# A change to a kernel

A Trainium2 kernel in raw Bass. Each change is traced through the code before it is run; then its result is given, and at the end why.

## The inputs

From the reference program:

~~~python
D_MODEL = 1024
BATCH = 1
SEQ = 1024
DEPTH = 1
DEC_BATCH = 1
DEC_SEQ = 32
PAST_LEN = 2048
CHUNK = 64
N_META = 16
D_LRU = 512
LRU_BLOCKS = 8
LRU_BLOCK = D_LRU // LRU_BLOCKS
CONV_W = 4
LRU_C = 8.0
MLSTM_HEADS = 4
MLSTM_HEAD_DIM = 128
D_MLSTM = MLSTM_HEADS * MLSTM_HEAD_DIM
D_MIX = D_LRU + D_MLSTM
D_IN = 2 * D_LRU + 4 * D_MLSTM + 2 * MLSTM_HEADS
PEER_HEADS = 8
PEER_KEYS = 128
PEER_EXPERTS = PEER_KEYS * PEER_KEYS
PEER_QDIM = 256
PEER_HALF = PEER_QDIM // 2
PEER_TOPK = 16
PEER_BLOCK = 128
EPS = 1e-6
kernel_name = 'hymba_rglru_mlstm_peer_stream_step'
~~~

The reference program's inputs, by name, type and shape:

~~~text
x_prompt: float32 [1, 1024, 1024]
x_sample: float32 [1, 32, 1024]
state_conv: float32 [1, 1, 3, 512]
state_lru: float32 [1, 1, 512]
state_mlstm_c: float32 [1, 1, 4, 128, 128]
state_mlstm_n: float32 [1, 1, 4, 128]
state_mlstm_m: float32 [1, 1, 4]
meta_tokens: float32 [16, 1024]
w_in: float32 [1, 1024, 3080]
b_gates: float32 [1, 8]
conv_w: float32 [1, 4, 512]
conv_b: float32 [1, 512]
lru_wa: float32 [1, 8, 64, 64]
lru_ba: float32 [1, 512]
lru_wx: float32 [1, 8, 64, 64]
lru_bx: float32 [1, 512]
lru_lambda: float32 [1, 512]
mlstm_norm: float32 [1, 512]
w_out: float32 [1, 1024, 1024]
norm_mix: float32 [1, 1024]
norm_ffn: float32 [1, 1024]
peer_wq: float32 [1, 1024, 2048]
peer_keys1: float32 [1, 128, 128]
peer_keys2: float32 [1, 128, 128]
peer_u: float32 [1, 16384, 1024]
peer_v: float32 [1, 16384, 1024]
norm_final: float32 [1024]
~~~

## The kernel

This version passes the check below. Parts that the changes do not touch are left out, as marked.

~~~python
import numpy as np
import concourse.bass as bass
from concourse import mybir
from contextlib import ExitStack
D_MODEL = 1024
SEQ = 1024
SAMPLE = 32
META = 16
D_LRU = 512
HEADS = 4
HEAD = 128
CONV_W = 4
D_IN = 2 * D_LRU + 4 * HEADS * HEAD + 2 * HEADS
PEER_HEADS = 8
TOPK = 16
P = 128
CM = D_MODEL // P
FT = D_LRU // P
BLOCKS = SEQ // P
EPS = 1e-6
GELU_CUBIC = 0.044715
GELU_SCALE = -2.0 * (2.0 / np.pi) ** 0.5
COPIES = P // SAMPLE
RING = 8
SETS = 8
LAG = TOPK + 2
GROUPS = P // SAMPLE
QUERY_SLOTS = 5
VECS = 5 * FT + CM
MASKED = -1.0e30
HEAD_TICKS = TOPK
BLOCK_TICKS = PEER_HEADS * HEAD_TICKS
QUERY_TICKS = 5
T_QUERY = 1
T_NORM, T_XT, T_XT_OUT = 30, 35, 36
PARTS = (0, 2, 4, 5)
WIDE_PARTS = (0, 2, 3, 5)
OUT_PARTS = WIDE_PARTS + tuple(7 + t for t in WIDE_PARTS)
T_XL, T_GATES, T_GL, T_Q, T_K, T_V, T_O = 37, 43, 45, 52, 59, 66, 73
T_CONV = 44
T_ROWS = 46
T_GELU = 51
T_LRU = 55
T_CHUNK = 74
T_OUT = 91
T_NORM2 = 105
T_QUERY0 = 110
T_MIXER = T_NORM
T_SAMPLE_Q = 30
MIXER_PACE = 5
MIXER_LEAD = 3
def spread(ap, axis, n):
    shape = list(ap.shape)
    shape[axis] = n
    return ap.to_broadcast(shape)
def is_count(v, number):
    return isinstance(v, int) and v == number
def program(nc, x_prompt, x_sample, meta, w_in, vecs, conv_w, b_gates, lru_wa, lru_wx, w_out, ffn_row, final_row,
            wq, keys, peer_u, peer_v, conv0, lru0, c0, m0, y_prompt, y_sample, conv_out, lru_out, c_out, m_out):
    fp32, u32 = mybir.dt.float32, mybir.dt.uint32
    ALU, ACT, AX = mybir.AluOpType, mybir.ActivationFunctionType, mybir.AxisListType
    ctx = ExitStack()
    with ctx:
        def sb(name, shape, dt=fp32):
            return ctx.enter_context(nc.sbuf_tensor(name, shape, dt))
        def sem(name):
            return ctx.enter_context(nc.semaphore(name))
        win = sb("win", [P, CM, D_IN])
        wout = sb("wout", [P, CM, D_MODEL])
        wa = sb("wa", [P, FT, P])
        wx = sb("wx", [P, FT, P])
        keysT = sb("keysT", [P, 2, P])
        ffn_bc = sb("ffn_bc", [P, D_MODEL])
        final_bc = sb("final_bc", [P, D_MODEL])
        vec = sb("vec", [P, VECS])
        cw = sb("cw", [P, FT, CONV_W])
        bg = sb("bg", [HEADS, 2])
        ident = sb("ident", [P, P])
        mask = sb("mask", [P, P])
        rep = sb("rep", [P, SAMPLE])
# ... lines 81 to 85 left out
        decay_c = sb("decay_c", [P, 2 * FT])
        sp_t = sb("sp_t", [P, 6, FT])
        ring = sb("ring", [P, RING, D_MODEL])
        idx = sb("idx", [P, PEER_HEADS * TOPK], u32)
        gate = sb("gate", [P, PEER_HEADS * TOPK])
        dots = sb("dots", [P, PEER_HEADS * TOPK])
        coef = sb("coef", [P, PEER_HEADS * TOPK])
        gl_a = sb("gl_a", [P, TOPK])
        gl_b = sb("gl_b", [P, TOPK])
        wv = sb("wv", [P, SETS, SAMPLE])
        idxv = sb("idxv", [P, P], u32)
        coefv = sb("coefv", [P, P])
        ef = sb("ef", [P, TOPK])
        takes = sb("takes", [P, GROUPS, P])
        h = sb("h", [P, D_MODEL])
        xn = sb("xn", [P, D_MODEL])
        xT = sb("xT", [P, CM, P])
        xl = sb("xl", [P, FT, CONV_W - 1 + P])
        G = sb("G", [P, FT, P])
# ... lines 105 to 109 left out
        C = sb("C", [P, HEADS, HEAD + 1])
# ... lines 111 to 116 left out
        stat = sb("stat", [P, 9])
# ... lines 118 to 144 left out
        BOTH = SAMPLE + META
        def wq_s(ft):
            return ring[:, ft % QUERY_SLOTS, :].rearrange("p (c t) -> p c t", c=CM)
        acc = ctx.enter_context(nc.psum_tensor("acc", [P, D_MODEL], fp32))
        xcur = ctx.enter_context(nc.psum_tensor("xcur", [P, D_MODEL], fp32))
        bank = [ctx.enter_context(nc.psum_tensor(f"bank{b}", [P, 512], fp32)) for b in range(4)]
        bA, bB, bC, bD = bank
        def by4(b):
            return b[:, :].rearrange("p (f t) -> p f t", f=FT)
        def pair(b):
            return b[:, 0:2 * (HEAD + 1)].rearrange("p (h e) -> p h e", h=2)
        s_small = sem("s_small")
        s_rows_bc = sem("s_rows_bc")
# ... lines 158 to 176 left out
        s_idx_ps, s_idxv, s_coef_ps, s_coefv, s_takes = sem("s_idx_ps"), sem("s_idxv"), sem("s_coef_ps"), sem("s_coefv"), sem("s_takes")
        s_acc_out, s_rstd_y, s_y = sem("s_acc_out"), sem("s_rstd_y"), sem("s_y")
# ... lines 179 to 185 left out
        s_kt_ps, s_kw, s_s_ps, s_p, s_num_ps, s_num, s_c_ps, s_c = (sem(f"s_{n}") for n in ("kt_ps", "kw", "s_ps", "p", "num_ps", "num", "c_ps", "c"))
        s_o_ps, s_o, s_o1, s_so, s_hsq, s_hrs, s_ym, s_ym_ps, s_ymT = (sem(f"s_{n}") for n in ("o_ps", "o", "o1", "so", "hsq", "hrs", "ym", "ym_ps", "ymT"))
        s_out_ps, s_h2, s_rstd2, s_xn2, s_x2_ps, s_x2 = (sem(f"s_{n}") for n in ("out_ps", "h2", "rstd2", "xn2", "x2_ps", "x2"))
        s_qp_ps, s_q2, s_score, s_topk, s_gmax, s_gate, s_sel = (sem(f"s_{n}") for n in ("qp_ps", "q2", "score", "topk", "gmax", "gate", "sel"))
        s_qs_tile, s_qrow, s_qs_ps, s_q2s, s_score_s = (sem(f"s_{n}") for n in ("qs_tile", "qrow", "qs_ps", "q2s", "score_s"))
        s_rows_ps, s_rowbuf = sem("s_rows_ps"), sem("s_rowbuf")
        s_pool_turn, s_dve_turn, s_sp_turn = sem("s_pool_turn"), sem("s_dve_turn"), sem("s_sp_turn")
        s_dve, s_act = sem("s_dve"), sem("s_act")
        def streams_before(b):
            return 0 if b is None else b + 1
        def experts_before(b):
            return 0 if b is None else b * P + SAMPLE
        def heads_before(b):
            return 0 if b is None else b * PEER_HEADS + SAMPLE // TOPK
        def n_experts(b):
            return SAMPLE if b is None else P
        def column(b, e):
            return P - SAMPLE + e if b is None else e
        def row_of(which, b, e):
            lead = 2 * SAMPLE + LAG
            if b is None:
                turns, place = 0, 2 * e + LAG + 1 if which else e if e < LAG else 2 * e - LAG
            elif which:
                turns, place = b * (2 * P // RING), lead + 2 * e + 1
                if is_count(b, BLOCKS - 1) and e >= P - LAG:
                    place = lead + e + P - LAG
            elif e >= LAG:
                turns, place = b * (2 * P // RING), lead + 2 * e - 2 * LAG
            else:
                turns, place = (b - 1) * (2 * P // RING), lead + 2 * (P - LAG) + 2 * e
            return place % RING, (turns + place // RING + 1) * 16
        def group_column(j):
            head, k, g = j // TOPK, j % TOPK // GROUPS, j % GROUPS
            return TOPK * head + GROUPS * g + k
        def spread_bank(tick):
            return bD if 64 <= tick < 72 else bC if 80 <= tick < 104 else bB
        def spread_of(b):
            return b[:, 0:GROUPS * TOPK].rearrange("p (g j) -> p g j", g=GROUPS)
        def picked_head(tick):
            head, off = divmod(tick - T_QUERY - 9, QUERY_TICKS)
            if off == 0 and 0 <= head < PEER_HEADS - 1:
                return head + 1
            return None
        def rows_count(name):
            return ("xl", "gates", "gl", "q", "k").index(name) + 1
        def projected(v):
            return 1 if is_count(v, 0) or is_count(v, 1) else v
        def tokens_of(v, n):
            return slice(SAMPLE, SAMPLE + n) if is_count(v, 1) else slice(0, n)
        def looped(v):
            return not isinstance(v, int)
        block = ctx.enter_context(nc.Block())
        @block.sync
        def _(sp):
            w_cols = w_in.rearrange("(c p) n -> p c n", p=P)
            def load_win(g):
                lo, hi = 512 * g, min(512 * g + 512, D_IN)
                sp.dma_start(win[:, :, lo:hi], w_cols[:, :, lo:hi]).then_inc(s_win[g], 16)
            def held():
                sp.sem_inc(s_sp_turn, 1)
            def load_wq(b, tiles):
                for ft in tiles:
                    if ft < 2:
                        sp.wait_ge(s_ym_ps, streams_before(b) + 1)
                    else:
                        sp.wait_ge(s_qp_ps, b * 16 + ft - 1)
                    held()
                    sp.dma_start(wq_buf[ft % 2][:, :, :], wq[ft]).then_inc(s_wq[ft % 2], 16)
            def store_states(stream, v, w):
                sp.wait_ge(s_lru, v + 1)
                sp.dma_start(conv_out[stream], xl[:, :, 0:CONV_W - 1]).then_inc(s_state_out, 16)
                sp.dma_start(lru_out[stream], hst[:, :]).then_inc(s_state_out, 16)
                sp.wait_ge(s_c, v + 1)
                sp.dma_start(c_out[stream], C[:, :, :]).then_inc(s_state_out, 16)
                sp.dma_start(m_out[stream], mst[:, :]).then_inc(s_state_out, 16)
            def store_y(b, dst):
                sp.wait_ge(s_y, streams_before(b) + 1)
                held()
                sp.dma_start(dst, xn[0:n_experts(b), :]).then_inc(s_y_out, 16)
            def load_x(b, block):
                sp.wait_ge(s_xcur, streams_before(b))
                held()
                sp.wait_ge(s_y_out, 16 * b)
                held()
                sp.dma_start(xn[:, :], block).then_inc(s_x, 16)
            sp.dma_start(xn[0:SAMPLE, :], x_sample).then_inc(s_x, 16)
            sp.dma_start(xn[SAMPLE:BOTH, :], meta).then_inc(s_x, 16)
            sp.dma_start(vec[:, :], vecs).then_inc(s_small, 16)
            sp.dma_start(cw[:, :, :], conv_w).then_inc(s_small, 16)
# ... lines 275 to 282 left out
            for half in range(2):
                lo = half * 64
                sp.dma_start(wa[lo:lo + 64, :, lo:lo + 64], lru_wa[half]).then_inc(s_blocks, 16)
                sp.dma_start(wx[lo:lo + 64, :, lo:lo + 64], lru_wx[half]).then_inc(s_blocks, 16)
            for g in (6, 1, 2, 3, 4, 5):
                load_win(g)
            sp.dma_start(ffn_bc[:, :], spread(ffn_row, 0, P)).then_inc(s_rows_bc, 16)
            sp.dma_start(final_bc[:, :], spread(final_row, 0, P)).then_inc(s_rows_bc, 16)
            sp.dma_start(wout[:, :, :], w_out.rearrange("(c p) n -> p c n", p=P)).then_inc(s_wout, 16)
            for ft in range(QUERY_SLOTS):
                sp.dma_start(wq_s(ft), wq[ft]).then_inc(s_wq_s[ft], 16)
            store_states(0, 0, 0)
            for ft in range(QUERY_SLOTS, 2 * PEER_HEADS):
                sp.wait_ge(s_qs_tile, ft - QUERY_SLOTS + 1)
                sp.dma_start(wq_s(ft), wq[ft]).then_inc(s_wq_s[ft % QUERY_SLOTS], 16)
            sp.wait_ge(s_lru, 2)
            sp.dma_start(xn[:, :], x_prompt[0:P, :]).then_inc(s_x, 16)
            load_wq(0, range(10))
            store_y(None, y_sample)
# ... lines 302 to 313 left out
        def _(pool):
            pool.memset(wa[:, :, :], 0.0).then_inc(s_zero, 1)
            pool.memset(wx[:, :, :], 0.0).then_inc(s_zero, 1)
            pool.memset(ident[:, :], 0.0).then_inc(s_pool, 1)
            pool.memset(mask[:, :], 0.0).then_inc(s_pool, 1)
            pool.memset(rep[:, :], 0.0).then_inc(s_pool, 1)
            pool.memset(ones4[:, :], 1.0).then_inc(s_const, 1)
            pool.memset(eps[:, :], EPS).then_inc(s_const, 1)
            pool.memset(vt[:, :, HEAD:HEAD + 1], 1.0).then_inc(s_const, 1)
            pool.iota(iota[:, :], pattern=[[1, TOPK]], base=0, channel_multiplier=0,
                      allow_small_or_imprecise_dtypes=True).then_inc(s_const, 1)
            pool.wait_ge(s_pool, 3)
            pool.affine_select(out=ident[:, :], in_=ident[:, :], compare_op=ALU.not_equal, fill=1.0, base=0,
                               pattern=[[-1, P]], channel_multiplier=1).then_inc(s_const, 1)
            pool.affine_select(out=mask[:, :], in_=mask[:, :], compare_op=ALU.is_ge, fill=MASKED, base=0,
                               pattern=[[1, P]], channel_multiplier=-1).then_inc(s_const, 1)
            for q in range(COPIES):
                pool.affine_select(out=rep[:, :], in_=rep[:, :], compare_op=ALU.not_equal, fill=1.0,
                                   base=-SAMPLE * q, pattern=[[-1, SAMPLE]], channel_multiplier=1).then_inc(s_pool, 1)
                pool.wait_ge(s_pool, 4 + q)
            U, V = 0, 1
            def gathers(order, held):
                for place, (which, b, e) in enumerate(order):
                    if which == U and e % TOPK == 0:
                        pool.wait_ge(s_sel, heads_before(b) + e // TOPK + 1)
                    if which == V and b is not None and e % TOPK == 0:
                        pool.wait_ge(s_idxv, b * PEER_HEADS + e // TOPK + 1)
                    old = order[place - RING] if place >= RING else held[place] if held else None
                    if old:
                        pool.wait_ge((s_dot, s_vsum)[old[0]], experts_before(old[1]) + old[2] + 1)
                    if b is None and which == U and e == QUERY_SLOTS:
                        pool.wait_ge(s_sel, SAMPLE // TOPK)
                        pool.wait_ge(s_k_ps, 2)
                    pool.sem_inc(s_pool_turn, 1)
                    slot, _ = row_of(which, b, e)
                    rows_at = idx[:, column(b, e):column(b, e) + 1]
                    if which == V and b is not None:
                        rows_at = idxv[:, group_column(e):group_column(e) + 1]
                    pool.indirect_dma_start(
                        out=ring[:, slot, :], out_offset=None, in_=(peer_u, peer_v)[which],
                        in_offset=bass.IndirectOffsetOnAxis(ap=rows_at, axis=0)).then_inc(s_row[slot], 16)
            def side_by_side(b, ticks):
                return [x for t in ticks for x in ((U, b, t), (V, b, t - LAG))]
            def over(b):
                last = (None, SAMPLE - LAG) if is_count(b, 0) else (b - 1, P - LAG)
                return [x for t in range(LAG) for x in ((U, b, t), (V, last[0], last[1] + t))]
            pool.wait_ge(s_qs_tile, 2 * PEER_HEADS)
            first = [(U, None, t) for t in range(LAG)] + side_by_side(None, range(LAG, SAMPLE))
            gathers(first + over(0), None)
            with pool.Fori(0, BLOCKS - 1) as b:
                gathers(side_by_side(b, range(LAG, P)) + over(b + 1), over(b)[-RING:])
            b = BLOCKS - 1
            gathers(side_by_side(b, range(LAG, P)) + [(V, b, j) for j in range(P - LAG, P)], over(b)[-RING:])
        @block.tensor
        def _(pe):
            def mm(out, lhsT, rhs, start=True, stop=True):
                return nc.tensor.matmul(out, lhsT, rhs, start=start, stop=stop)
            def project(out, lo, width, n):
                for c in range(CM):
                    last = mm(out, win[:, c, lo:lo + width], xT[:, c, 0:n], start=c == 0, stop=c == CM - 1)
                return last
            def project_rows(out, lo, width, n):
                for c in range(CM):
                    last = mm(out, xT[:, c, 0:n], win[:, c, lo:lo + width], start=c == 0, stop=c == CM - 1)
                last.then_inc(s_rows_ps, 1)
            def project_part(v, n, b, lo, part, name):
                if n == P:
                    return project(by4(b)[:, part, 0:n], lo + P * part, P, n)
                if part == 0 and v == 0:
                    project_rows(b[0:BOTH, :], lo, 512, BOTH)
                if part == FT - 1:
                    pe.wait_ge(s_rowbuf, rows_count(name))
                    mine = tokens_of(v, n)
                    for f in range(FT):
                        last = nc.tensor.transpose(by4(b)[:, f, 0:n], rowbuf[name][mine, P * f:P * f + P], ident[mine, mine])
                    return last
            def mixer(v, w, n, full, tick, b=None):
                if tick == T_XT:
                    if not is_count(v, 0):
                        pe.wait_ge(s_c, v)
                        pe.wait_ge(s_lru, v)
                    else:
                        pe.wait_ge(s_const, 6)
                    if looped(v):
                        pe.wait_ge(s_q2, (w - 1) * 16)
                    if full:
                        pe.wait_ge(s_xn, projected(v))
                        m = BOTH if is_count(v, 0) else n
                        for c in range(CM):
                            last = nc.tensor.transpose(by4(bank[2 + c // 4])[:, c % 4, 0:m], xn[0:m, c * P:(c + 1) * P], ident[0:m, 0:m])
                        last.then_inc(s_xt_ps, 1)
                if tick - T_XL in PARTS:
# ... lines 406 to 414 left out
                if tick == T_GATES:
                    pe.wait_ge(s_win[6], 16)
                    if b is not None:
                        pe.wait_ge(s_idxv, b * PEER_HEADS + PEER_HEADS)
                        pe.wait_ge(s_coefv, b * PEER_HEADS + 2)
                    if n == P:
                        project(bB[0:HEADS, 0:n], D_IN - 2 * HEADS, HEADS, n)
# ... lines 422 to 526 left out
                if tick == T_CHUNK + 10:
                    if b is not None:
                        pe.wait_ge(s_coefv, b * PEER_HEADS + 5)
                    pe.wait_ge(s_kw, v + 1)
                    pe.wait_ge(s_cols, v + 1)
# ... lines 532 to 540 left out
                if tick == T_OUT - 2:
                    pe.wait_ge(s_ym, w + 1)
                    pe.wait_ge(s_c, v + 1)
                    for f in range(HEADS):
                        last = nc.tensor.transpose(by4(bC)[:, f, 0:n], t1[0:n, f, :], ident[0:n, 0:n])
                    last.then_inc(s_ym_ps, 1)
                if tick - T_OUT in OUT_PARTS:
                    c = OUT_PARTS.index(tick - T_OUT)
                    if c == 0:
                        pe.wait_ge(s_wout, 16)
                        pe.wait_ge(s_ymT, w + 1)
                        pe.wait_ge(s_num, w + 1)
                        pe.wait_ge(s_lru, v + 1)
                    y = G[:, c, 0:n] if c < FT else xc[:, c - FT, 0:n]
                    for half in range(2):
                        last = mm(bank[half][0:n, :], y, wout[:, c, 512 * half:512 * half + 512], start=c == 0, stop=c == CM - 1)
                    if c == CM - 1:
                        last.then_inc(s_out_ps, 1)
                if tick == T_NORM2 + 3:
                    pe.wait_ge(s_xn2, w + 1)
                    if b is not None:
                        pe.wait_ge(s_coefv, b * PEER_HEADS + 6)
                    for c in range(CM):
                        last = nc.tensor.transpose(by4(bank[2 + c // 4])[:, c % 4, 0:n], xn[0:n, c * P:(c + 1) * P], ident[0:n, 0:n])
                    last.then_inc(s_x2_ps, 1)
            def query(b, head, step):
                half, part = divmod(step, 2)
                if not 0 <= step < 4:
                    return
                ft = 2 * head + half
                if part == 0:
                    if ft == 0:
                        pe.wait_ge(s_x2, streams_before(b) + 1)
                    if ft >= 2:
                        pe.wait_ge(s_q2, b * 16 + ft - 1)
                    pe.wait_ge(s_wq[half], b * 128 + 16 * head + 16)
                    for c in range(CM):
                        last = mm(bank[2 + half][:, 0:P], wq_buf[half][:, c, :], xT[:, c, :], start=c == 0, stop=c == CM - 1)
                    last.then_inc(s_qp_ps, 1)
                else:
                    if half == 0 and head >= 1:
                        pe.wait_ge(s_topk, heads_before(b) + head)
                    pe.wait_ge(s_q2, b * 16 + ft + 1)
                    mm(bA[:, P * half:P * half + P], q2[:, half, :], keysT[:, half, :]).then_inc(s_score, 1)
            def query_sample(tick):
                ft = tick - T_SAMPLE_Q
# ... lines 587 to 608 left out
            def take_up(b):
                n = n_experts(b)
                pe.wait_ge(s_h2, streams_before(b) + 1)
                if b is None:
                    pe.wait_ge(s_topk, 2)
                else:
                    pe.wait_ge(s_acc_out, streams_before(b))
                if b is None:
                    for half in range(2):
                        last = mm(acc[0:n, 512 * half:512 * half + 512], ident[0:n, 0:n], h[0:n, 512 * half:512 * half + 512], stop=False)
                else:
                    mm(acc[:, 0:512], ident[:, :], h[:, 0:512], stop=False)
                    for to, of in ((0, 64), (64, 0)):
                        last = mm(acc[to:to + 64, 512:1024], ident[:, of:of + 64], h[:, 512:1024], stop=False)
                last.then_inc(s_acc0, 1)
            def spread_rows(out, values, done):
                for g in range(GROUPS):
                    last = mm(spread_of(out)[:, g, :], takes[:, g, :], values)
                last.then_inc(done, 1)
            def spread_choice(b, head, tick):
                if is_count(b, 0) and head == 0:
                    pe.wait_ge(s_takes, 1)
                pe.wait_ge(s_sel, heads_before(b) + head + 1)
                if head == 0:
                    if not is_count(b, 0):
                        pe.wait_ge(s_coefv, (b - 1) * PEER_HEADS + PEER_HEADS - 1)
                elif tick > TOPK or not is_count(b, 0):
                    pe.wait_ge(s_coefv, b * PEER_HEADS + (tick - 1) // TOPK)
                spread_rows(bB, ef[:, :], s_idx_ps)
            def spread_coef(b, g, tick, more):
                pe.wait_ge(s_coef, heads_before(b) + g + 1)
                if spread_bank(tick) is bB:
                    seen = PEER_HEADS
                    if g == 0:
                        seen = 3
                    if g == 1:
                        seen = 6
                    if g == PEER_HEADS - 1 and not is_count(b, BLOCKS - 1):
                        seen = PEER_HEADS + 1
                    pe.wait_ge(s_idxv, b * PEER_HEADS + seen)
                if more:
                    if tick == 3 * TOPK + 1:
                        pe.wait_ge(s_mrow, b + 4)
                    if tick == 4 * TOPK + 1:
                        pe.wait_ge(s_q, b + 3)
                    if tick == 5 * TOPK + 1:
                        pe.wait_ge(s_p, b + 3)
                if g or not is_count(b, 0):
                    pe.wait_ge(s_coefv, b * PEER_HEADS + g)
                spread_rows(spread_bank(tick), coef[:, TOPK * g:TOPK * g + TOPK], s_coef_ps)
            def expert_sum(b, j):
                n = n_experts(b)
                slot, arrived = row_of(1, b, j)
                pe.wait_ge(s_row[slot], arrived)
                pe.wait_ge(s_wv, experts_before(b) + j + 1)
                final = j == n - 1 if b is None else j >= n - GROUPS
                for half in range(2):
                    lo = 0 if b is None else SAMPLE * ((j + GROUPS // 2 * half) % GROUPS)
                    last = mm(acc[lo:lo + SAMPLE, 512 * half:512 * half + 512], wv[:, j % SETS, :],
                              ring[:, slot, 512 * half:512 * half + 512], start=False, stop=final)
                last.then_inc(s_vsum, 1)
            def beside(b, tick, more):
                for head in range(1, PEER_HEADS):
                    query(b, head, tick - T_QUERY - QUERY_TICKS * (head - 1))
                head = picked_head(tick)
                if head is not None:
                    spread_choice(b, head, tick)
                if tick % TOPK == 1 and tick > TOPK:
                    spread_coef(b, tick // TOPK - 1, tick, more)
                if more:
                    mixer(b + 3, b + 2, P, True, tick, b)
                    query(b + 1, 0, tick - T_QUERY0)
                    if tick == T_QUERY0 + 9:
                        spread_choice(b + 1, 0, tick)
# ... lines 683 to 692 left out
                    mixer(2, 1, P, True, t)
                    query(0, 0, t - T_QUERY0)
                    if t == T_QUERY0 + 9:
                        spread_choice(0, 0, t)
            for tick in range(LAG):
                expert_sum(None, SAMPLE - LAG + tick)
                beside(0, tick, False)
            take_up(0)
            with pe.Fori(0, BLOCKS - 1) as b:
                for tick in range(LAG, BLOCK_TICKS):
                    expert_sum(b, tick - LAG)
                    beside(b, tick, True)
                for tick in range(LAG):
                    expert_sum(b, P - LAG + tick)
                    if tick == 1:
                        spread_coef(b, PEER_HEADS - 1, tick, False)
                    beside(b + 1, tick, False)
                take_up(b + 1)
            b = BLOCKS - 1
            for tick in range(LAG, BLOCK_TICKS):
                expert_sum(b, tick - LAG)
                beside(b, tick, False)
            for tick in range(LAG):
                expert_sum(b, P - LAG + tick)
                if tick == 1:
                    spread_coef(b, PEER_HEADS - 1, tick, False)
        @block.scalar
        def _(act):
            count = [0]
            def link(ins):
                count[0] += 1
                ins.then_inc(s_act, 1)
                act.wait_ge(s_act, count[0])
            def restart():
                act.sem_clear(s_act)
                count[0] = 0
            def a(out, in_, func, **kw):
                return nc.scalar.activation(out, in_, func, **kw)
            def rstd(n, col, width):
                link(a(stat[0:n, col + 1:col + 2], stat[0:n, col:col + 1], ACT.Ln, scale=1.0 / width, bias=eps[0:n, :]))
                return a(stat[0:n, col + 2:col + 3], stat[0:n, col + 1:col + 2], ACT.Exp, scale=-0.5)
            def logistic(t, bias):
                link(a(t, t, ACT.Ln, bias=bias))
                return a(t, t, ACT.Exp, scale=-1.0)
            def rows_out(b, width, name):
                act.wait_ge(s_rows_ps, rows_count(name))
                a(rowbuf[name][0:BOTH, :], b[0:BOTH, 0:width], ACT.Copy).then_inc(s_rowbuf, 1)
            def mixer(v, w, n, full, tick):
# ... lines 741 to 752 left out
                if full and tick == T_NORM:
                    act.wait_ge(s_x, 32 if is_count(v, 0) else 16 * v + 16)
                    junk = h[:, :] if n == P else t34[0:m, :, :].rearrange("p f t -> p (f t)")
                    if n == P:
# ... lines 757 to 759 left out
                    link(rstd(m, 0, D_MODEL))
                    a(xn[0:m, :], xn[0:m, :], ACT.Copy, scale=stat[0:m, 2:3]).then_inc(s_xn, 1)
                if full and tick == T_XT_OUT:
                    act.wait_ge(s_small, 64)
# ... lines 764 to 862 left out
            def weigh(hh, chosen):
                act.wait_ge(s_gmax, chosen)
                g = gate[:, TOPK * hh:TOPK * hh + TOPK]
                a(g, g, ACT.Exp, bias=gmax[:, hh:hh + 1], accum_out=gsum[:, hh:hh + 1]).then_inc(s_gate, 1)
            def query(b, head, step):
                half = (step - 1) // 2
                if step in (1, 3):
                    ft = 2 * head + half
                    act.wait_ge(s_qp_ps, b * 16 + ft + 1)
                    if ft >= 2:
                        act.wait_ge(s_score, b * 16 + ft - 1)
                    a(q2[:, half, :], bank[2 + half][:, 0:P], ACT.Copy).then_inc(s_q2, 1)
                if step == 7:
                    weigh(head, heads_before(b) + head + 1)
            def query_sample(tick):
                for group in range(2):
                    if tick == T_SAMPLE_Q + 8 * group + 8:
                        act.wait_ge(s_qs_tile, 8 * group + 8)
                        a(qrow_s, acc[:, 512 * group:512 * group + 256], ACT.Copy).then_inc(s_qrow, 1)
                    if tick == T_SAMPLE_Q + 8 * group + 10:
                        act.wait_ge(s_qs_ps, group + 1)
                        a(q2_s[:, :, :], acc[:, 512 * group + 256:512 * group + 512].rearrange("p (f t) -> p f t", f=2),
                          ACT.Copy).then_inc(s_q2s, 1)
                    if tick == T_SAMPLE_Q + 8 * group + 15:
                        weigh(PEER_HEADS - 2 + group, group + 1)
            def take_over(b):
                act.wait_ge(s_xn2, streams_before(b) + 1)
                act.wait_ge(s_x2, streams_before(b) + 1)
                if b is None:
                    for q in range(COPIES):
                        last = a(xcur[SAMPLE * q:SAMPLE * q + SAMPLE, :], xn[0:SAMPLE, :], ACT.Copy)
                else:
                    act.wait_ge(s_dot, experts_before(b))
                    last = a(xcur[:, :], xn[:, :], ACT.Copy)
                last.then_inc(s_xcur, 1)
            def gelu_exp(b, g):
                act.wait_ge(s_arg, heads_before(b) + g + 1)
                a(gl_a[:, :], gl_a[:, :], ACT.Exp, scale=GELU_SCALE).then_inc(s_gexp, 1)
            def spread_coef(b, g, tick):
                act.wait_ge(s_coef_ps, b * PEER_HEADS + g + 1)
                act.wait_ge(s_wv, experts_before(b))
                for q in range(COPIES):
                    mine = slice(SAMPLE * q, SAMPLE * q + SAMPLE)
                    last = a(coefv[mine, TOPK * g:TOPK * g + TOPK].rearrange("p (g k) -> p g k", g=GROUPS),
                             spread_of(spread_bank(tick))[mine, :, GROUPS * q:GROUPS * q + GROUPS], ACT.Copy)
                last.then_inc(s_coefv, 1)
            def weights(b, j):
                if b is None:
                    if j % TOPK == 0:
                        act.wait_ge(s_coef, heads_before(b) + j // TOPK + 1)
                    at = coef[:, column(b, j):column(b, j) + 1]
                else:
                    if j % TOPK == 0:
                        act.wait_ge(s_coefv, b * PEER_HEADS + j // TOPK + 1)
                    at = coefv[:, group_column(j):group_column(j) + 1]
                if b is not None or j >= SETS:
                    act.wait_ge(s_vsum, experts_before(b) + j - SETS + 1)
                a(wv[:, j % SETS, :], rep[:, :], ACT.Copy, scale=at).then_inc(s_wv, 1)
            def finish(b):
                n = n_experts(b)
                act.wait_ge(s_vsum, experts_before(b) + n)
                y = xn[0:n, :]
                if b is None:
                    link(a(y, acc[0:n, :], ACT.Copy))
                else:
                    a(y[:, 0:512], acc[:, 0:512], ACT.Copy)
                    for to, of in ((0, 64), (64, 0)):
                        last = a(y[to:to + 64, 512:1024], acc[of:of + 64, 512:1024], ACT.Copy)
                    link(last)
                link(a(acc[0:n, :], y, ACT.Square, accum_out=stat[0:n, 6:7]))
                act.sem_inc(s_acc_out, 1)
                rstd(n, 6, D_MODEL).then_inc(s_rstd_y, 1)
            def beside(b, tick, more):
                for head in range(1, PEER_HEADS):
                    query(b, head, tick - T_QUERY - QUERY_TICKS * (head - 1))
                if tick % TOPK == 1 and tick > TOPK:
                    spread_coef(b, tick // TOPK - 1, tick)
                if more:
                    mixer(b + 3, b + 2, P, True, tick)
                    query(b + 1, 0, tick - T_QUERY0)
# ... lines 943 to 1007 left out
        def _(dve):
            count = [0]
            def link(ins):
                count[0] += 1
                ins.then_inc(s_dve, 1)
                dve.wait_ge(s_dve, count[0])
                return ins
            def held():
                dve.sem_inc(s_dve_turn, 1)
            def restart():
                dve.sem_clear(s_dve)
                count[0] = 0
# ... lines 1020 to 1043 left out
            def top16(values, work, out_v, out_i):
                link(dve.max(out_v[:, 0:8], values))
                link(dve.match_replace(work, out_v[:, 0:8], values, -3.0e38))
                link(dve.max(out_v[:, 8:16], work))
                dve.max_index(out_i[:, 0:8], out_v[:, 0:8], values)
                return link(dve.max_index(out_i[:, 8:16], out_v[:, 8:16], work))
            def pick(which, temps):
                oh = temps[0].rearrange("p (k j) -> p k j", k=TOPK)
                link(tt(oh, spread(ci[:, 1 + which, :].unsqueeze(2), 2, TOPK),
                        spread(iota[:, :].unsqueeze(1), 1, TOPK), ALU.is_equal))
                link(tt(oh, oh, spread(topi[:, which, :].unsqueeze(1), 1, TOPK), ALU.mult))
                link(dve.tensor_reduce(eh[:, which, :], oh, AX.X, ALU.add))
# ... lines 1056 to 1077 left out
            def query(b, head, step, tick):
                step -= 4
                if not 0 <= step < 5:
                    return
                if step == 0:
                    dve.wait_ge(s_score, b * 16 + 2 * head + 2)
                    held()
                if step == 4:
                    if tick >= LAG and head > 0:
                        dve.wait_ge(s_acc0, streams_before(b) + 1)
                    elif not is_count(b, 0):
                        dve.wait_ge(s_vsum, experts_before(b - 1) + TOPK * head + TOPK)
                pair_of = [bA[:, P * half:P * half + P] for half in range(2)]
                choose(pair_of, choice, head, heads_before(b) + head + 1, step)
            def spread_choice(b, head):
                dve.wait_ge(s_idx_ps, b * PEER_HEADS + head + 1)
                for q in range(COPIES):
                    mine = slice(SAMPLE * q, SAMPLE * q + SAMPLE)
                    last = dve.tensor_copy(idxv[mine, TOPK * head:TOPK * head + TOPK].rearrange("p (g k) -> p g k", g=GROUPS),
                                           spread_of(bB)[mine, :, GROUPS * q:GROUPS * q + GROUPS])
                last.then_inc(s_idxv, 1)
            def query_sample(tick):
                for group in range(2):
                    step = tick - (T_SAMPLE_Q + 8 * group + 12)
                    if 0 <= step < 5:
                        if step == 0:
                            dve.wait_ge(s_score_s, group + 1)
                        pair_of = [acc[:, 512 * group + P * half:512 * group + P * half + P] for half in range(2)]
                        choose(pair_of, choice_s, PEER_HEADS - 2 + group, group + 1, step)
            def mixer(v, w, n, full, tick):
# ... lines 1108 to 1184 left out
                if tick == T_V + 7:
                    dve.wait_ge(s_kt_ps, v + 1)
                    dve.wait_ge(s_cols, v + 1)
                    mine = tokens_of(v, n)
                    tt(kw[mine, :, :], by4(bC)[mine, :, :], spread(cols[mine, 2, :].unsqueeze(2), 2, HEAD), ALU.mult).then_inc(s_kw, 1)
                if full and tick == T_CHUNK + 1:
                    dve.wait_ge(s_bc_ps, w + 1)
                    tt(t3[0:n, :, 0:n], by4(bA)[0:n, :, 0:n], spread(mask[0:n, 0:n].unsqueeze(1), 1, HEADS), ALU.add).then_inc(s_wmask, 1)
                    dve.wait_ge(s_q, w + 1)
                    tt(t2[:, :, 0:n], by4(bB)[:, :, 0:n], qT[:, :, 0:n], ALU.mult).then_inc(s_qd, 1)
# ... lines 1195 to 1217 left out
                if tick == T_CHUNK + 12:
                    dve.wait_ge(s_c_ps, v + 1)
                    for f in range(HEADS):
                        last = stt(C[:, f, :], C[:, f, :], cols[:, 4, f:f + 1], pair(bank[2 + f // 2])[:, f % 2, :], ALU.mult, ALU.add)
                    last.then_inc(s_c, 1)
                if not full:
                    return
                if tick == T_CHUNK + 13:
                    dve.wait_ge(s_so, w + 1)
                if tick == T_CHUNK + 14:
                    link(tt(t1[0:n, :, :], t1[0:n, :, :], sigo[0:n, :, :], ALU.mult))
                    dve.wait_ge(s_hrs, w + 1)
                    tt(t1[0:n, :, :], t1[0:n, :, :], spread(hstat[0:n, :].unsqueeze(2), 2, HEAD), ALU.mult).then_inc(s_ym, 1)
                if tick == T_NORM2:
                    dve.wait_ge(s_out_ps, w + 1)
                    dve.wait_ge(s_xn, projected(v))
                    for half in range(2):
                        last = tt(h[0:n, 512 * half:512 * half + 512], bank[half][0:n, :], h[0:n, 512 * half:512 * half + 512], ALU.add)
                    last.then_inc(s_h2, 1)
                if tick == T_NORM2 + 2:
                    if is_count(v, 0):
                        dve.wait_ge(s_rows_bc, 32)
                    dve.wait_ge(s_rstd2, w + 1)
                    stt(xn[0:n, :], h[0:n, :], stat[0:n, 5:6], ffn_bc[0:n, :], ALU.mult, ALU.mult).then_inc(s_xn2, 1)
            def dot(b, e):
                slot, arrived = row_of(0, b, e)
                if e == 0:
                    dve.wait_ge(s_xcur, streams_before(b) + 1)
                dve.wait_ge(s_row[slot], arrived)
                row = ring[:, slot, :]
                stt(row, row, 1.0, xcur[:, :], ALU.mult, ALU.mult, accum_out=dots[:, column(b, e):column(b, e) + 1]).then_inc(s_dot, 1)
            def gelu_arg(b, g):
                first = column(b, TOPK * g)
                d = dots[:, first:first + TOPK]
                dve.wait_ge(s_dot, experts_before(b) + TOPK * g + TOPK)
                link(tt(gl_a[:, :], d, d, ALU.mult))
                link(ts(gl_a[:, :], gl_a[:, :], GELU_CUBIC, 1.0, ALU.mult, ALU.add))
                link(tt(gl_a[:, :], gl_a[:, :], d, ALU.mult))
                ts(gl_a[:, :], gl_a[:, :], -50.0, None, ALU.max).then_inc(s_arg, 1)
                dve.wait_ge(s_gate, heads_before(b) + g + 1)
                link(dve.reciprocal(ginv[:, :], gsum[:, first // TOPK:first // TOPK + 1]))
                link(stt(gl_b[:, :], d, ginv[:, :], gate[:, first:first + TOPK], ALU.mult, ALU.mult))
            def coefficients(b, g):
                dve.wait_ge(s_gexp, heads_before(b) + g + 1)
                link(ts(gl_a[:, :], gl_a[:, :], 1.0, None, ALU.add))
                link(dve.reciprocal(gl_a[:, :], gl_a[:, :]))
                tt(coef[:, column(b, TOPK * g):column(b, TOPK * g) + TOPK], gl_a[:, :], gl_b[:, :], ALU.mult).then_inc(s_coef, 1)
            def dots_of(b, e):
                dot(b, e)
                if e % TOPK == TOPK - 1:
                    gelu_arg(b, e // TOPK)
            def finish(b):
                n = n_experts(b)
                dve.wait_ge(s_rstd_y, streams_before(b) + 1)
                y = xn[0:n, :]
                stt(y, y, stat[0:n, 8:9], final_bc[0:n, :], ALU.mult, ALU.mult).then_inc(s_y, 1)
            def beside(b, tick, more):
                for head in range(1, PEER_HEADS):
                    query(b, head, tick - T_QUERY - QUERY_TICKS * (head - 1), tick)
                head = picked_head(tick)
                if head is not None:
                    spread_choice(b, head)
                if more:
                    mixer(b + 3, b + 2, P, True, tick)
                    query(b + 1, 0, tick - T_QUERY0, tick)
                    if tick == T_QUERY0 + 9:
                        spread_choice(b + 1, 0)
# ... lines 1285 to 1341 left out
def kernel(**inputs):
# ... lines 1343 to 1345 left out
    def channels(x):
        x = x.reshape(x.shape[0], -1, P)
        return np.ascontiguousarray(x.transpose(2, 1, 0))
    def halves(x):
        return np.ascontiguousarray(x.reshape(FT, 2, 64, 64).transpose(1, 2, 0, 3))
# ... lines 1351 to 1384 left out
    aps = [nc.dram_tensor(k, v.shape, fp32, kind="ExternalInput").ap() for k, v in ins.items()]
    aps += [nc.dram_tensor(k, s, fp32, kind="ExternalOutput").ap() for k, s in outs.items()]
    program(nc, *aps)
    r = run_bass_kernel_spmd(nc, [ins], core_ids=[0]).results[0]
    def states(s):
        return (r["conv_out"][s].transpose(2, 1, 0).reshape(1, 1, CONV_W - 1, D_LRU),
                r["lru_out"][s].T.reshape(1, 1, D_LRU),
                r["c_out"][s][:, :, 0:HEAD].transpose(1, 0, 2)[None, None],
                r["c_out"][s][:, :, HEAD].T[None, None],
                r["m_out"][s].reshape(1, 1, HEADS))
# ... lines 1395 to 1397 left out
~~~

## The check

Each version is built for the chip and then run in the instruction-level simulator with its race detector on. The run must end, and the outputs must be finite and agree with the reference within bounds. A version can fail by a data race, a semaphore race, a deadlock, NaN or inf, wrong values, a read of memory that it has not written, or a refusal by the build. The simulator fills memory that was never written with NaN and refuses most reads of bytes that still belong to an earlier tile.

## Change 1, to the kernel above

~~~diff
--- before.py
+++ after.py
@@ -21,11 +21,12 @@
 GELU_CUBIC = 0.044715
 GELU_SCALE = -2.0 * (2.0 / np.pi) ** 0.5
 COPIES = P // SAMPLE
-RING = 8
+RING = 10
 SETS = 8
 LAG = TOPK + 2
 GROUPS = P // SAMPLE
 QUERY_SLOTS = 5
+ROW_PARTS = 4
 VECS = 5 * FT + CM
 MASKED = -1.0e30
 HEAD_TICKS = TOPK
@@ -70,8 +71,7 @@
         wa = sb("wa", [P, FT, P])
         wx = sb("wx", [P, FT, P])
         keysT = sb("keysT", [P, 2, P])
-        ffn_bc = sb("ffn_bc", [P, D_MODEL])
-        final_bc = sb("final_bc", [P, D_MODEL])
+        norms = sb("norms", [2 * ROW_PARTS, D_MODEL // ROW_PARTS])
         vec = sb("vec", [P, VECS])
         cw = sb("cw", [P, FT, CONV_W])
         bg = sb("bg", [HEADS, 2])
@@ -189,6 +189,7 @@
         s_qp_ps, s_q2, s_score, s_topk, s_gmax, s_gate, s_sel = (sem(f"s_{n}") for n in ("qp_ps", "q2", "score", "topk", "gmax", "gate", "sel"))
         s_qs_tile, s_qrow, s_qs_ps, s_q2s, s_score_s = (sem(f"s_{n}") for n in ("qs_tile", "qrow", "qs_ps", "q2s", "score_s"))
         s_rows_ps, s_rowbuf = sem("s_rows_ps"), sem("s_rowbuf")
+        s_ffn_ps, s_final_ps = sem("s_ffn_ps"), sem("s_final_ps")
         s_pool_turn, s_dve_turn, s_sp_turn = sem("s_pool_turn"), sem("s_dve_turn"), sem("s_sp_turn")
         s_dve, s_act = sem("s_dve"), sem("s_act")
         def streams_before(b):
@@ -201,19 +202,38 @@
             return SAMPLE if b is None else P
         def column(b, e):
             return P - SAMPLE + e if b is None else e
+        def slots_of(places):
+            turns = -(-places // RING)
+            short = turns * RING - places
+            table, used = [], [0] * RING
+            for turn in range(turns):
+                cut = (turn + 1) * short // turns - turn * short // turns
+                for slot in range(RING - cut):
+                    table.append((slot, used[slot]))
+                    used[slot] += 1
+            return table
+        def uses(table, slot):
+            return sum(1 for taken, _ in table if taken == slot)
+        LEAD = 2 * SAMPLE + LAG
+        lead_slots, loop_slots = slots_of(LEAD), slots_of(2 * P)
         def row_of(which, b, e):
-            lead = 2 * SAMPLE + LAG
-            if b is None:
-                turns, place = 0, 2 * e + LAG + 1 if which else e if e < LAG else 2 * e - LAG
-            elif which:
-                turns, place = b * (2 * P // RING), lead + 2 * e + 1
+            if b is None or is_count(b, 0) and not which and e < LAG:
+                if b is None:
+                    place = 2 * e + LAG + 1 if which else e if e < LAG else 2 * e - LAG
+                else:
+                    place = LEAD - 2 * LAG + 2 * e
+                slot, use = lead_slots[place]
+                return slot, (use + 1) * 16
+            if which:
+                turns, place = b, 2 * e + 1
                 if is_count(b, BLOCKS - 1) and e >= P - LAG:
-                    place = lead + e + P - LAG
+                    place = e + P - LAG
             elif e >= LAG:
-                turns, place = b * (2 * P // RING), lead + 2 * e - 2 * LAG
+                turns, place = b, 2 * e - 2 * LAG
             else:
-                turns, place = (b - 1) * (2 * P // RING), lead + 2 * (P - LAG) + 2 * e
-            return place % RING, (turns + place // RING + 1) * 16
+                turns, place = b - 1, 2 * (P - LAG) + 2 * e
+            slot, use = loop_slots[place]
+            return slot, (turns * uses(loop_slots, slot) + (uses(lead_slots, slot) + use + 1)) * 16
         def group_column(j):
             head, k, g = j // TOPK, j % TOPK // GROUPS, j % GROUPS
             return TOPK * head + GROUPS * g + k
@@ -286,8 +306,9 @@
                 sp.dma_start(wx[lo:lo + 64, :, lo:lo + 64], lru_wx[half]).then_inc(s_blocks, 16)
             for g in (6, 1, 2, 3, 4, 5):
                 load_win(g)
-            sp.dma_start(ffn_bc[:, :], spread(ffn_row, 0, P)).then_inc(s_rows_bc, 16)
-            sp.dma_start(final_bc[:, :], spread(final_row, 0, P)).then_inc(s_rows_bc, 16)
+            for a, row in enumerate((ffn_row, final_row)):
+                sp.dma_start(norms[ROW_PARTS * a:ROW_PARTS * a + ROW_PARTS, :],
+                             row.rearrange("o (c n) -> (o c) n", c=ROW_PARTS)).then_inc(s_rows_bc, 16)
             sp.dma_start(wout[:, :, :], w_out.rearrange("(c p) n -> p c n", p=P)).then_inc(s_wout, 16)
             for ft in range(QUERY_SLOTS):
                 sp.dma_start(wq_s(ft), wq[ft]).then_inc(s_wq_s[ft], 16)
@@ -333,19 +354,23 @@
                 pool.wait_ge(s_pool, 4 + q)
             U, V = 0, 1
             def gathers(order, held):
-                for place, (which, b, e) in enumerate(order):
+                last = {}
+                for which, b, e in held:
+                    last[row_of(which, b, e)[0]] = (which, b, e)
+                for which, b, e in order:
                     if which == U and e % TOPK == 0:
                         pool.wait_ge(s_sel, heads_before(b) + e // TOPK + 1)
                     if which == V and b is not None and e % TOPK == 0:
                         pool.wait_ge(s_idxv, b * PEER_HEADS + e // TOPK + 1)
-                    old = order[place - RING] if place >= RING else held[place] if held else None
+                    slot, _ = row_of(which, b, e)
+                    old = last.get(slot)
+                    last[slot] = (which, b, e)
                     if old:
                         pool.wait_ge((s_dot, s_vsum)[old[0]], experts_before(old[1]) + old[2] + 1)
                     if b is None and which == U and e == QUERY_SLOTS:
                         pool.wait_ge(s_sel, SAMPLE // TOPK)
                         pool.wait_ge(s_k_ps, 2)
                     pool.sem_inc(s_pool_turn, 1)
-                    slot, _ = row_of(which, b, e)
                     rows_at = idx[:, column(b, e):column(b, e) + 1]
                     if which == V and b is not None:
                         rows_at = idxv[:, group_column(e):group_column(e) + 1]
@@ -359,11 +384,11 @@
                 return [x for t in range(LAG) for x in ((U, b, t), (V, last[0], last[1] + t))]
             pool.wait_ge(s_qs_tile, 2 * PEER_HEADS)
             first = [(U, None, t) for t in range(LAG)] + side_by_side(None, range(LAG, SAMPLE))
-            gathers(first + over(0), None)
+            gathers(first + over(0), [])
             with pool.Fori(0, BLOCKS - 1) as b:
-                gathers(side_by_side(b, range(LAG, P)) + over(b + 1), over(b)[-RING:])
+                gathers(side_by_side(b, range(LAG, P)) + over(b + 1), over(b))
             b = BLOCKS - 1
-            gathers(side_by_side(b, range(LAG, P)) + [(V, b, j) for j in range(P - LAG, P)], over(b)[-RING:])
+            gathers(side_by_side(b, range(LAG, P)) + [(V, b, j) for j in range(P - LAG, P)], over(b))
         @block.tensor
         def _(pe):
             def mm(out, lhsT, rhs, start=True, stop=True):
@@ -396,6 +421,7 @@
                         pe.wait_ge(s_const, 6)
                     if looped(v):
                         pe.wait_ge(s_q2, (w - 1) * 16)
+                        pe.wait_ge(s_y, w - 1)
                     if full:
                         pe.wait_ge(s_xn, projected(v))
                         m = BOTH if is_count(v, 0) else n
@@ -556,10 +582,18 @@
                         last = mm(bank[half][0:n, :], y, wout[:, c, 512 * half:512 * half + 512], start=c == 0, stop=c == CM - 1)
                     if c == CM - 1:
                         last.then_inc(s_out_ps, 1)
+                if tick == T_NORM2 - 1:
+                    if is_count(v, 0):
+                        pe.wait_ge(s_rows_bc, 32)
+                    pe.wait_ge(s_ymT, w + 1)
+                    pe.wait_ge(s_c, v + 1)
+                    if b is not None:
+                        pe.wait_ge(s_coefv, b * PEER_HEADS + 6)
+                    for part in range(ROW_PARTS):
+                        last = norm_part(bank[2 + part // 2][:, 256 * (part % 2):256 * (part % 2) + 256], 0, part)
+                    last.then_inc(s_ffn_ps, 1)
                 if tick == T_NORM2 + 3:
                     pe.wait_ge(s_xn2, w + 1)
-                    if b is not None:
-                        pe.wait_ge(s_coefv, b * PEER_HEADS + 6)
                     for c in range(CM):
                         last = nc.tensor.transpose(by4(bank[2 + c // 4])[:, c % 4, 0:n], xn[0:n, c * P:(c + 1) * P], ident[0:n, 0:n])
                     last.then_inc(s_x2_ps, 1)
@@ -621,6 +655,18 @@
                     for to, of in ((0, 64), (64, 0)):
                         last = mm(acc[to:to + 64, 512:1024], ident[:, of:of + 64], h[:, 512:1024], stop=False)
                 last.then_inc(s_acc0, 1)
+            def norm_part(out, which, part):
+                row = ROW_PARTS * which + part
+                return mm(out, spread(ident[0:2 * ROW_PARTS, row:row + 1], 1, P), norms[:, :])
+            def final_row(b, tick):
+                if tick % 5 or tick // 5 >= ROW_PARTS:
+                    return
+                part = tick // 5
+                if part == 0:
+                    pe.wait_ge(s_y, streams_before(b))
+                last = norm_part(bank[part][:, 256:512], 1, part)
+                if part == ROW_PARTS - 1:
+                    last.then_inc(s_final_ps, 1)
             def spread_rows(out, values, done):
                 for g in range(GROUPS):
                     last = mm(spread_of(out)[:, g, :], takes[:, g, :], values)
@@ -696,6 +742,7 @@
                         spread_choice(0, 0, t)
             for tick in range(LAG):
                 expert_sum(None, SAMPLE - LAG + tick)
+                final_row(None, tick)
                 beside(0, tick, False)
             take_up(0)
             with pe.Fori(0, BLOCKS - 1) as b:
@@ -706,6 +753,7 @@
                     expert_sum(b, P - LAG + tick)
                     if tick == 1:
                         spread_coef(b, PEER_HEADS - 1, tick, False)
+                    final_row(b, tick)
                     beside(b + 1, tick, False)
                 take_up(b + 1)
             b = BLOCKS - 1
@@ -716,6 +764,7 @@
                 expert_sum(b, P - LAG + tick)
                 if tick == 1:
                     spread_coef(b, PEER_HEADS - 1, tick, False)
+                final_row(b, tick)
         @block.scalar
         def _(act):
             count = [0]
@@ -1235,10 +1284,12 @@
                         last = tt(h[0:n, 512 * half:512 * half + 512], bank[half][0:n, :], h[0:n, 512 * half:512 * half + 512], ALU.add)
                     last.then_inc(s_h2, 1)
                 if tick == T_NORM2 + 2:
-                    if is_count(v, 0):
-                        dve.wait_ge(s_rows_bc, 32)
+                    dve.wait_ge(s_ffn_ps, w + 1)
                     dve.wait_ge(s_rstd2, w + 1)
-                    stt(xn[0:n, :], h[0:n, :], stat[0:n, 5:6], ffn_bc[0:n, :], ALU.mult, ALU.mult).then_inc(s_xn2, 1)
+                    for half in range(2):
+                        last = stt(xn[0:n, 512 * half:512 * half + 512], h[0:n, 512 * half:512 * half + 512], stat[0:n, 5:6],
+                                   bank[2 + half][0:n, :], ALU.mult, ALU.mult)
+                    last.then_inc(s_xn2, 1)
             def dot(b, e):
                 slot, arrived = row_of(0, b, e)
                 if e == 0:
@@ -1269,8 +1320,11 @@
             def finish(b):
                 n = n_experts(b)
                 dve.wait_ge(s_rstd_y, streams_before(b) + 1)
-                y = xn[0:n, :]
-                stt(y, y, stat[0:n, 8:9], final_bc[0:n, :], ALU.mult, ALU.mult).then_inc(s_y, 1)
+                dve.wait_ge(s_final_ps, streams_before(b) + 1)
+                for part in range(ROW_PARTS):
+                    y = xn[0:n, 256 * part:256 * part + 256]
+                    last = stt(y, y, stat[0:n, 8:9], bank[part][0:n, 256:512], ALU.mult, ALU.mult)
+                last.then_inc(s_y, 1)
             def beside(b, tick, more):
                 for head in range(1, PEER_HEADS):
                     query(b, head, tick - T_QUERY - QUERY_TICKS * (head - 1), tick)
~~~

### Trace

1. Hunks in order.
- `RING` 8 to 10, `ROW_PARTS = 4`: `ring` grows by 2 × 4096 bytes.
- `ffn_bc`, `final_bc` replaced by `norms` [8, 256].
- New semaphores `s_ffn_ps`, `s_final_ps`.
- `slots_of`, `uses`, new `row_of`: slot and `s_row` counts.
- SP loads both rows into `norms`, `s_rows_bc` +16 each.
- `gathers` tracks the last user per slot; `held` is all of `over(b)`.
- PE `T_XT` gains `pe.wait_ge(s_y, w - 1)` when looped.
- PE tick 104 writes the ffn row into bC, bD; the `s_coefv` wait moves from tick 108 to 104.
- `norm_part`, `final_row` write `bank[part][:, 256:512]` at ticks 0, 5, 10, 15 of each LAG phase.
- DVE tick 107 reads bC, bD; DVE `finish` reads columns 256:512 of all four banks.

2. Space. SBUF per partition: +8192 − 8192 + 1024 = +1024 bytes; the total cannot be formed. PSUM is unchanged. The creation of `s_row` and the views onto `ring` other than `wq_s` lie in left-out lines.

3. Slot tables. `LEAD` = 64 + 18 = 82: turns 9, short 8. The cut is 0 for turn 0 and 1 for turns 1 to 8, so 10 + 8 × 9 = 82 places; slot 9 is used once, the others nine times. Loop: 256 places, turns 26, short 4, cuts at turns 6, 12, 19, 25; 22 × 10 + 4 × 9 = 256; slot 9 has 22 uses, the others 26.

4. Do places match issue order? `first` holds 18 + 28 = 46 entries; `over(0)` puts (U, 0, t) at 46 + 2t, equal to `LEAD - 2 * LAG + 2 * e`. (V, None, 14 + t) gets 2e + 19 = 47 + 2t. In the loop, (U, b, 18) gets place 0 and (V, b, 0) place 1; (U, b+1, t) gets 220 + 2t with `turns` = b; (V, b, 110 + t) gets 221 + 2t. In the last block (V, 7, 110) gets 220. Slot 0, b = 0, place 0: (0 + 9 + 0 + 1) × 16 = 160, the tenth gather into that slot. For b = 1: (26 + 9 + 1) × 16 = 576, the 36th. The counts agree.

5. Does `held` name the right earlier user when b is a register? With symbolic b, `over(b)` maps to `loop_slots` places 220 to 255, while on trip b = 0 the real entries used `lead_slots` places 46 to 81. Lead turn 8 is places 73 to 81 on slots 0 to 8; loop turn 25 is places 247 to 255 on slots 0 to 8. Both are `over` entries 27 to 35, so slots 0 to 8 match. Slot 9: loop place 246 is entry 26, (U, b, 13), a wait on `s_dot`; on trip 0 its real last user was lead place 9, long consumed. The `s_vsum` counts: entry 27 is (V, b−1, 123), count (b−1) × 128 + 32 + 124, which is 28 at b = 0; the real (V, None, 27) also gives 28. This closes.

6. Shorter or longer reuse distance. The distance is 9 or 10 places, never below the former 8, so no new cycle arises from Pool. Lead place 5, the guard `e == QUERY_SLOTS`, comes before slots 8 and 9 are first gathered into.

7. Operands. `norm_part` uses `lhsT` = `ident[0:8, row]` broadcast to [8, 128] and `rhs` = `norms` [8, 256], both from partition 0; the output is 256 fp32 columns within one bank. The product picks row `row` of `norms`: parts 0 to 3 of the ffn row fill bC then bD in column order, matching `bank[2 + half]`. On a zero-step stationary operand the Trainium skill does not say; this stays open. Each DVE `stt` has one PSUM tensor input. `norms` is read first at v = 0 after `pe.wait_ge(s_rows_bc, 32)`, both loads complete.

8. Tick 104 write of bC, bD. Earlier readers: the `ymT` copy of bC, closed by `s_ymT >= w + 1`; the `C` update, closed by `s_c >= v + 1`; ACT `spread_coef` at tick 97 on bC (g = 5, count b × 8 + 6), closed by the moved wait. The tick 108 transposes follow `s_xn2`, raised by the last DVE read. The `start=True` writes clear bits only in bC and bD, where no group is open; `OUT_PARTS` accumulates in bA and bB. No fault here.

9. `final_row` against other engines in the same bank. The Trainium skill, page "PSUM — Partial Sum Buffer", states that two engines on one bank and quadrant collide even at disjoint columns. All writes span 128 partitions. The only wait is `s_y` at part 0.
- Tick 0, bA: the previous reader is DVE `choose` for head 0 on bA; PE's `spread_choice(b + 1, 0)` waited on `s_sel` earlier, which follows it.
- Tick 5, bB, in the loop: at tick 1 PE runs `spread_coef(b, 7, 1, False)`; `spread_bank(1)` is bB, so ACT's `spread_coef` reads `bB[:, 0:64]` after `s_coef_ps`. Is that read finished by tick 5? PE waits at ticks 1 to 5 on `s_q2` and `s_wv`. `expert_sum(b, 112)` at tick 2 needs `s_wv` for j = 112, and `weights` at j = 112 waits `s_coefv >= b * 8 + 8`, that very read. Closed by that chain.
- Tick 10, bC: `query` head 2 step 0 wrote bC at tick 6, ACT read it, and PE at tick 7 waited `s_q2 >= b * 16 + 5`. The next use is tick 11. Free.
- Tick 15, bD: head 3 step 2 at tick 13, `s_q2` waited at tick 14. Free.

10. DVE `finish` reads. It runs after `s_rstd_y`, that is after all 18 LAG ticks of `expert_sum`, and reads bA, bB, bC, bD. PE then continues with `take_up` and ticks 18 onward, where `beside` still runs `query` for heads 4 to 7: head h starts at tick 1 + 5(h − 1), so head 4 runs ticks 16 to 19, head 5 ticks 21 to 24. Tick 18 writes `bD[:, 0:P]` (head 4, step 2), tick 19 writes bA columns 128:256 and ACT reads bD, tick 21 writes bC. What orders these against DVE's reads? PE waits there, among others, on `s_q2`, `s_wq`, `s_topk`, `s_wv`, `s_row`, and in `take_up` on `s_acc_out`, which ACT raises before `rstd(n, 6, ...)`. So PE passes `take_up` just as ACT starts the `rstd` that releases DVE `finish`. No wait on `s_y` comes before tick 35, where `s_y >= w - 1` appears. The tick 18 group of eight matmuls into bD needs `s_q2 >= b * 16 + 8` and `s_wq`; none of these derives from DVE `finish`. `expert_sum` at tick 18 needs `weights(b, 0)`, resting on `s_coefv` and `s_coef` for head 0, raised by DVE after dot 15; its place relative to `finish` in DVE's stream is in left-out lines. On the printed lines, ACT's read of bD at tick 19 and PE's writes to bD and bA are unordered with DVE's reads of the same banks at other columns.

11. Are the bytes themselves overwritten before `finish`? Queries use columns 0:256 of bA and 0:128 of bC, bD; spreads use columns 0:64 of bB. Columns 256:512 survive until tick 35, guarded by `s_y`. Values stay right; only the bank-level overlap remains.

12. Weighing. Slot arithmetic, counts and values close. Open points are the broadcast stationary operand at build time, which is unknown, and the same-bank accesses of step 10, where no printed wait separates DVE `finish` from PE and ACT on bD, bA. The latter follows from printed lines and arises at the first `finish(None)`. The forecast is a PSUM bank race.

Verdict before the run: it fails with a data race (chance of passing: 42 in 100).

### Result

The version failed with a data race.

~~~text
PsumBankConflict: PSUM bank conflict (core 0): PE WRITE(bank3) and the earlier DVE READ(bank3) both use PSUM bank 7, partitions 0-31, and nothing orders them: the earlier instruction is DVE instruction #470 and engine PE is only synchronized with DVE instructions through #459.
Prior Instruction I-9349 : DVE TensorScalarPtr out=[dt.float32@xn_set+768:[[1024, 32], [1, 256]]] in=[dt.float32@xn_set+768:[[1024, 32], [1, 256]], dt.float32@stat_set+8:[[9, 32], [1, 1]], dt.float32@bank3_set+256:[[512, 32], [1, 256]]] op0=AluOpType.mult reverse0=False op1=AluOpType.mult reverse1=False apply_transpose=False is_tensor_scalar_addr=False is_scalar_tensor_tensor=True is_tensor_tensor_scan=False negate_second_output=False  update:S[s_y]++1
Current Instruction I-4552 :  PE Matmult wait:S[s_wq1]>=R[PE_tmp_4549] out=[dt.float32@bank3_set:[[512, 128], [1, 128]]] in=[dt.float32@xT_set:[[1024, 128], [1, 128]], dt.float32@t34_set:[[1024, 128], [1, 128]]] start_tensor_calc=True stop_tensor_calc=False tile_size=(128, 128) tile_position=(0, 0) 
~~~

## Trying a fix

Step 10 found it: DVE #470 is the part 3 multiply of `finish(None)`, reading `bank3` columns 256:512, and PE I-4552 is the tick 18 query write to `bank3`, synchronized only through #459. PE has to wait for `s_y` between `take_up` and tick 18.

~~~diff
--- before.py
+++ after.py
@@ -656,4 +656,5 @@
                         last = mm(acc[to:to + 64, 512:1024], ident[:, of:of + 64], h[:, 512:1024], stop=False)
                 last.then_inc(s_acc0, 1)
+                pe.wait_ge(s_y, streams_before(b))
             def norm_part(out, which, part):
                 row = ROW_PARTS * which + part
~~~

For `take_up(0)` the count is 1, for `take_up(b + 1)` it is b + 2, exactly the preceding `finish`. ACT's tick 19 read of bD follows PE's write and is ordered too. PE's tick 17 writes precede `s_coef_ps`, which ACT awaits before its likely later `finish`. The risk is a deadlock if the left-out DVE loop puts `finish` after tick 20's `s_idx_ps` wait; `s_acc0` is already raised, and `finish(None)` likely precedes the loop. Chance of passing: 86 in 100.

The patched version passed the check.

The run confirms the cure: no bank conflict is left and the forecast's deadlock does not arise; the patched version was not run on a chip. The wait gives up the overlap of `finish` with `expert_sum(b, 0)` at tick 18, which writes only `acc`, and makes the wait at `T_XT` redundant. "PE has to wait" between `take_up` and tick 18 is too strict: a wait after `expert_sum(b, 0)` and just before the `beside` call of tick 18 would also do, placed both in the loop (`beside(b, tick, True)`) and in the last block (`beside(b, tick, False)`). The places of `finish` were guesses at left-out lines.

## Why change 1 failed

The deciding rule is bank-level: the Trainium skill, "PSUM — Partial Sum Buffer", states that two engines on one bank and quadrant collide regardless of address, so disjoint columns protect nothing. On a chip an overlap would raise `PSUM_COLLISION` and mostly give the reader wrong data (not run). Before the change DVE's `finish` read `final_bc` in SBUF and touched no PSUM, so the query matmuls needed no order against it.

The trace in hindsight. Step 10 decided it and holds. It leaned on left-out lines for the place of `finish` in DVE's stream; the message settles the accesses as unordered. Step 7's doubt on the broadcast `lhsT` is settled for the build and the simulator: the patched version passed. The further overlaps that step 10 finds on bA and with ACT were not reported, and the one wait precedes them too. Step 6 is false in "The distance is 9 or 10 places": slot 9 is skipped in the short turns, so its reuse distance reaches 19 places in the loop (places 59 and 78) and 82 from lead place 9 to loop place 9; that it never falls below 8 still holds, so the conclusion stands.

To carry over. When a constant moves from SBUF into spare columns of a PSUM bank that a pipelined stage still uses, list every other engine's access to that bank in the same quadrants around the new writes and reads, and find for each a wait, or a chain of waits, that orders it; disjoint columns do not separate them.
